# A change to a kernel

A Trainium2 kernel in raw Bass. Each change is traced through the code before it is run; then its result is given, and at the end why.

## The inputs

From the reference program:

~~~python
D_MODEL = 2048
BATCH = 1
SEQ = 512
DEPTH = 1
GRID_W = 64
CTX_LEN = 256
MLA_HEADS = 8
MLA_NOPE = 128
MLA_ROPE = 64
MLA_QK_DIM = MLA_NOPE + MLA_ROPE
MLA_V = 128
MLA_Q_RANK = 512
MLA_KV_RANK = 256
NA_HEADS = 8
NA_HEAD_DIM = 128
NA_KH = 8
NA_KW = 16
MLA_OUT = MLA_HEADS * MLA_V
NA_WIDTH = NA_HEADS * NA_HEAD_DIM
MIX_WIDTH = MLA_OUT + NA_WIDTH
IN_MLA = MLA_Q_RANK + MLA_KV_RANK + MLA_ROPE
IN_WIDTH = IN_MLA + 3 * NA_WIDTH
N_EXPERTS = 16
EC_CAPACITY_FACTOR = 2
D_EXPERT = 1024
ROPE_THETA = 10000.0
EPS = 1e-6
Q_BLOCK = 128
N_MOD = 6
MLA_SCALE = MLA_QK_DIM ** -0.5
NA_SCALE = NA_HEAD_DIM ** -0.5
kernel_name = "hybrid_mla_natten_ec_moe_dit"
_drawn_inputs = setup_inputs
def setup_inputs(seed: int = 0) -> dict:
    key = jax.random.key(seed)
    ks = jax.random.split(key, 32)
    f32 = jnp.float32
    D = D_MODEL
    def nrm(k, shape, scale):
        return jax.random.normal(k, shape, f32) * scale
    def gain(k, shape):
        return 1.0 + 0.02 * jax.random.normal(k, shape, f32)
    return {
        "x": nrm(ks[0], (BATCH, SEQ, D), 1.0),
        "c": nrm(ks[1], (BATCH, D), 1.0),
        "ctx": nrm(ks[2], (BATCH, CTX_LEN, D), 1.0),
        "c_ctx": nrm(ks[3], (D,), 1.0),
        "w_mod": nrm(ks[4], (DEPTH, D, N_MOD * D), 0.5 * D ** -0.5),
        "b_mod": nrm(ks[5], (DEPTH, N_MOD * D), 0.01),
        "g_norm1": gain(ks[6], (DEPTH, D)),
        "w_in": nrm(ks[7], (DEPTH, D, IN_WIDTH), D ** -0.5),
        "g_qa": gain(ks[8], (DEPTH, MLA_Q_RANK)),
        "w_qb": nrm(ks[9], (DEPTH, MLA_Q_RANK, MLA_HEADS * MLA_QK_DIM), MLA_Q_RANK ** -0.5),
        "g_kva": gain(ks[10], (DEPTH, MLA_KV_RANK)),
        "w_kvb": nrm(ks[11], (DEPTH, MLA_KV_RANK, MLA_HEADS * (MLA_NOPE + MLA_V)), MLA_KV_RANK ** -0.5),
        "g_q_mla": gain(ks[12], (DEPTH, MLA_QK_DIM)),
        "g_k_mla": gain(ks[13], (DEPTH, MLA_QK_DIM)),
        "g_q_na": gain(ks[14], (DEPTH, NA_HEAD_DIM)),
        "g_k_na": gain(ks[15], (DEPTH, NA_HEAD_DIM)),
        "rpb_na": nrm(ks[16], (DEPTH, NA_HEADS, 2 * NA_KH - 1, 2 * NA_KW - 1), 0.1),
        "g_out_mla": gain(ks[17], (DEPTH, MLA_OUT)),
        "g_out_na": gain(ks[18], (DEPTH, NA_WIDTH)),
        "w_out": nrm(ks[19], (DEPTH, MIX_WIDTH, D), MIX_WIDTH ** -0.5),
        "g_norm2": gain(ks[20], (DEPTH, D)),
        "w_router": nrm(ks[21], (DEPTH, D, N_EXPERTS), D ** -0.5),
        "w_gate": nrm(ks[22], (DEPTH, N_EXPERTS, D, D_EXPERT), D ** -0.5),
        "w_up": nrm(ks[23], (DEPTH, N_EXPERTS, D, D_EXPERT), D ** -0.5),
        "w_down": nrm(ks[24], (DEPTH, N_EXPERTS, D_EXPERT, D), D_EXPERT ** -0.5),
    }
def setup_inputs(seed=0):
    import zlib
    import numpy as np
    out = dict(_drawn_inputs(seed))
    spreads = {}
    factors = {'b_mod': 3.359,
     'g_norm1': 8.0,
     'g_qa': 8.0,
     'g_kva': 8.0,
     'g_q_mla': 8.0,
     'g_k_mla': 8.0,
     'g_q_na': 8.0,
     'g_k_na': 8.0,
     'rpb_na': 8.0,
     'g_out_mla': 8.0,
     'g_out_na': 8.0,
     'g_norm2': 8.0}
    for name, (base, spread) in spreads.items():
        noise = np.random.default_rng([zlib.crc32(name.encode()), seed]).standard_normal(out[name].shape)
        drawn = base * np.exp(spread * noise) if base else spread * noise
        out[name] = __import__('jax').numpy.asarray(drawn.astype(out[name].dtype))
    for name, factor in factors.items():
        out[name] = (out[name] * factor).astype(out[name].dtype)
    return out
~~~

## The kernel

This version passes the check below. Parts that the changes do not touch are left out, as marked.

~~~python
from contextlib import ExitStack
import numpy as np
import concourse.bass as bass
from concourse import mybir
F32 = mybir.dt.float32
F32R = mybir.dt.float32r
U32 = mybir.dt.uint32
ALU = mybir.AluOpType
ACT = mybir.ActivationFunctionType
AX = mybir.AxisListType
P = 128
D = 2048
KD = D // P
SEQ = 512
CTX = 256
TOK = SEQ + CTX
LT = SEQ // P
AT = TOK // P
GRID_W = 64
ROWS = SEQ // GRID_W
HEADS = 8
NOPE = 128
ROPE = 64
QK = NOPE + ROPE
VD = 128
Q_RANK = 512
KV_RANK = 256
NA_D = 128
# ... lines 29 to 38 left out
NB = 512
MODB = D // NB
# ... lines 41 to 45 left out
KV_N = IN_MLA - Q_RANK
# ... lines 47 to 50 left out
MOD_RING = 6
# ... lines 52 to 56 left out
UNITS = 2 * LT
KQ = 4
N_BLOCKS = 6
W_KV = 4
W_NA = 8
# ... lines 62 to 71 left out
Q_ACC = first_acc(W_NA)
K_ACC = first_acc(W_NA + 8)
V_ACC = first_acc(W_NA + 16)
LAST_OF = {t - LT: t for t in range(LT)}
# ... lines 76 to 85 stand in the diff
        if first <= n < first + tiles_of(W_NA + 4 * b):
            return b, n - first
# ... lines 88 to 93 stand in the diff
def mod_schedule():
    total = sum(slot_time(s) for s in range(MOD_FIRST, MOD_LAST))
    done, at, plan = 0, 0.0, {}
# ... lines 97 to 99 left out
        plan[s] = list(range(done, upto))
# ... lines 101 to 107 left out
def mod_rows_before(mb):
    return sum(mod_is_row(i) for i in range(mb))
def mods_ended(s, lag):
    return [mb for mb in range(MODS) if MOD_SLOT[KD * mb + KD - 1] + lag == s]
PROJ_A = {1: 1, 3: 4, 5: 7}
PROJ_B = {0: 0, 1: 2, 2: 3, 3: 5, 4: 6, 5: 8, 6: 9}
# ... lines 114 to 138 stand in the diff
                plan.append(("split", 0, u))
# ... lines 140 to 146 stand in the diff
    if at < 0:
        return []
    steps = []
    if at % 2 == 0 and at // 2 < PREP:
        steps.append(("proj", 0, at // 2))
    i = (at - 3) // 2
    if at >= 3 and at % 2 == 1 and i < PREP:
        steps += [("norm", 0, i)] * (i >= LT) + [("prep_turn", 0, i)]
    return steps
def out_plan():
    plan, rows = [], 0
# ... lines 158 to 169 stand in the diff
        self.tensor = tensor
# ... lines 171 to 179 left out
def build_layer(nc, t, out):
    ctx = ExitStack()
    with ctx:
# ... lines 183 to 195 left out
        arena = Arena(sb("arena", [P, 194 * K]))
# ... lines 197 to 202 left out
        mod_a = [arena.take((96 + 8 * i) * K, KQ, NB) for i in range(MOD_RING)]
# ... lines 204 to 206 left out
        moda_sum = arena.take(184.5 * K, NB)
# ... lines 208 to 213 left out
        kpe_rot = arena.take(134 * K, AT, ROPE)
# ... lines 215 to 228 left out
        m_q2T = [arena.take(a + 2 * K, SEQ) for a in m_at]
        m_kT = [arena.take(a + 4 * K, TOK) for a in m_at]
        m_k2T = [arena.take(a + 7 * K, TOK) for a in m_at]
# ... lines 232 to 261 left out
        xsT = arena.take(144 * K, KD, P)
# ... lines 263 to 280 left out
        csil = sb("csil", [P, KD, 32])
# ... lines 282 to 284 left out
        mul2 = sb("mul2", [P, KD])
        shift2 = modcol2[:, 0:KD]
# ... lines 287 to 292 left out
        rope_t = sb("rope_t", [P, 2, ROPE])
# ... lines 294 to 317 left out
        SM = ps("SM", [P, 1024])
        SN = ps("SN", [P, 512])
        TM = ps("TM", [P, 1024])
        TN = ps("TN", [P, 512])
        MJ = ps("MJ", [P, 512])
        TR = ps("TR", [P, 512])
# ... lines 324 to 330 stand in the diff
        OT = (TM[:, 896:896 + P], TN[:, P:2 * P])
# ... lines 332 to 334 left out
        x_sq, x_add, ss_step, diag_set, rb_full, rb_copied = (
            sem(n) for n in ("x_sq", "x_add", "ss_step", "diag_set", "rb_full", "rb_copied"))
        ma_in = [sem(f"ma_in{i}") for i in range(MOD_RING)]
        ma_used, ma_sum, ma_col, ma_free = (sem(n) for n in ("ma_used", "ma_sum", "ma_col", "ma_free"))
        mul_set, h_part, hi_set, lo_set = (sem(n) for n in ("mul_set", "h_part", "hi_set", "lo_set"))
        wr_in = [sem(f"wr_in{i}") for i in range(3)]
        w_high, w_low, w_used = (sem(n) for n in ("w_high", "w_low", "w_used"))
        acc_full, acc_free, v_free = (sem(n) for n in ("acc_full", "acc_free", "v_free"))
        ss_done, kpe_g, ms_done, rs_done, nrm_done = (sem(n) for n in ("ss_done", "kpe_g", "ms_done", "rs_done", "nrm_done"))
        rope_part, kpe_done = sem("rope_part"), sem("kpe_done")
# ... lines 345 to 347 left out
        brow_in, mod_step, mc_full, mc_free, modrow_out = (sem(n) for n in ("brow_in", "mod_step", "mc_full", "mc_free", "modrow_out"))
        pads_set = sem("pads_set")
# ... lines 350 to 352 left out
        mj_full, mj_taken, mj_squared, m_msd, m_rsd, m_nrmd, m_rope = (
            sem(n) for n in ("mj_full", "mj_taken", "mj_squared", "m_msd", "m_rsd", "m_nrmd", "m_rope"))
# ... lines 355 to 358 left out
        pv_full, o_set, o_free, ot_full, mix_high, mix_low = (
            sem(n) for n in ("pv_full", "o_set", "o_free", "ot_full", "mix_high", "mix_low"))
        wo_in = [sem(f"wo_in{i}") for i in range(2)]
        wo_high, wo_low = sem("wo_high"), sem("wo_low")
        g_sum, g_msd, g_rsd = sem("g_sum"), sem("g_msd"), sem("g_rsd")
        xr_in, gate1_in, router_in = sem("xr_in"), sem("gate1_in"), sem("router_in")
        y_full, y_free, x1_add = sem("y_full"), sem("y_free"), sem("x1_add")
# ... lines 366 to 378 left out
        xt2_full, xt2_free = sem("xt2_full"), sem("xt2_free")
# ... lines 380 to 400 left out
        def _(sp):
            def load_w(w):
                if w >= 3:
                    wait_used(sp, w - 3)
                if w < W_KV:
                    src = t["w_qa"][w]
                elif w < W_NA:
                    src = t["w_kv"][w - W_KV]
                else:
                    src = t["w_na"][(w - W_NA) // 4, (w - W_NA) % 4]
                n = src.shape[1]
                sp.dma_start(w_raw[w % 3][:, 0:n], src).then_inc(wr_in[w % 3], 16)
            for kq in range(4):
                sp.dma_start(xT[:, 4 * kq:4 * kq + 4, :], t["tokens_t"][kq].rearrange("p (k n) -> p k n", n=TOK)).then_inc(tok_in[kq], 16)
            for pos, b in enumerate(MOD_ORDER):
                for kq in range(4):
                    n = 4 * pos + kq
# ... lines 418 to 424 stand in the diff
            def load_mod(m):
                mb, kq = m // 4, m % 4
                if m >= 2:
                    sp.wait_ge(mod_step, 4 * (m - 1))
                if mod_is_row(mb) and kq == 0:
                    if mb == 0:
                        sp.wait_ge(zeroed, 2)
                    else:
                        before = mb - 1 if mod_is_row(mb - 1) else MODB - 1
# ... lines 434 to 500 left out
            for p in range(2, 2 * MODB):
                sp.wait_ge(y_full, LT * (p - 1))
                load_w_out(p)
                if p >= 3 and p % 2:
                    nb = p // 2 - 1
# ... lines 506 to 511 left out
            sp.wait_ge(y_free, LT * 2 * MODB)
# ... lines 513 to 518 left out
            sp.wait_ge(sc_out, 32 * PAIRS + 32)
# ... lines 520 to 539 stand in the diff
            def three_passes(dst, k, tile, w, j, n, first, last):
                rows = slice(tile * P, (tile + 1) * P)
                cols = slice(j * n, (j + 1) * n)
# ... lines 543 to 585 stand in the diff
                    pe.wait_ge(tq_free, n)
                if n < LT:
                    src = [norm_q[n % 2][:, i * P:(i + 1) * P] for i in range(4)]
                elif n < Q_ACC:
                    src = [norm_kv[n % 2][:, i * P:(i + 1) * P] for i in range(2)]
                else:
                    src = [na_nrm[n % 2][:, i, :] for i in range(4)]
# ... lines 593 to 623 left out
            def turn_prep(g, i):
# ... lines 625 to 632 left out
                    pe.wait_ge(m_nrmd, AT * g + i - LT + 1)
# ... lines 634 to 641 stand in the diff
                    n = first_acc(w) + tile
                    if tile == 0:
                        pe.wait_ge(w_low, w + 1)
                    if w % 4 == 0 and n >= 6:
                        before = n - 6
                        if before < V_ACC:
                            pe.wait_ge(acc_free, before + 1)
                        else:
                            pe.wait_ge(v_free, before - V_ACC + 1)
                    cols = KV_N if w < W_NA else NB
                    for j in range(KQ):
                        k = 4 * (w % 4) + j
                        mm = three_passes(bank(n)[:, 0:cols], k, tile, w, j, cols, k == 0, k == KD - 1)
                    if w % 4 == 3:
# ... lines 656 to 665 stand in the diff
                        project_prep(g, i)
                    elif kind == "prep_turn":
                        turn_prep(g, i)
            def scores(h, u):
                n, tile, a = UNITS * h + u, u // 2, h % 2
# ... lines 671 to 676 stand in the diff
                    if n >= 2:
# ... lines 678 to 690 stand in the diff
                    pe.matmul(SN[:, 0:WIN], q, na_kT[a][:, tile * P:tile * P + WIN], start=True, stop=True)
                    mm = pe.matmul(SN[:, WIN:WIN + CTX], q, na_kT[a][:, NA_KEYS:NA_KEYS + CTX], start=True, stop=True)
                mm.then_inc(s_full, 1)
            def turn_probs(h, u):
                n = UNITS * h + u
                pe.wait_ge(exp_done, n + 1)
                if n >= 2:
                    pe.wait_ge(mix_low, n - 1)
                else:
                    pe.wait_ge(v_free, N_ACC - V_ACC - (1, 0)[n])
                src, dst, chunks = (probs_m, TM, AT) if u % 2 == 0 else (probs_n, TN, 4)
# ... lines 702 to 720 left out
            for kind, h, i in PLAN:
# ... lines 722 to 725 left out
                elif kind == "scores":
                    scores(h, i)
                elif kind == "turn":
                    turn_probs(h, i)
                elif kind == "pv":
# ... lines 731 to 744 stand in the diff
                    if p == 1 and i == HEADS - 1 and tile == 0:
                        pe.wait_ge(mix_low, UNITS * HEADS)
# ... lines 747 to 753 stand in the diff
                if r:
                    pe.wait_ge(xt_free, r)
                for i in range(4):
                    k = 4 * nb + i
                    mm = pe.transpose(TR[:, i * P:(i + 1) * P], x1[:, tile, k * P:(k + 1) * P], ident[:])
                mm.then_inc(xt_full, 1)
            def route(nb, tile):
# ... lines 761 to 779 left out
            def turn_aff(tile):
                pe.wait_ge(lg_aff, tile + 1)
                pe.wait_ge(y_free, LT * 2 * MODB - 4)
                if tile >= 2:
                    pe.wait_ge(at_free, tile - 1)
# ... lines 785 to 795 stand in the diff
                    route(a, tile)
                elif kind == "soft" and tile >= 1:
# ... lines 798 to 810 left out
            def gather(pair, q):
                if q == 0:
                    pe.wait_ge(member_set, pair + 1)
                    if pair:
                        pe.wait_ge(pay_set, 4 * pair)
# ... lines 816 to 822 stand in the diff
                    for tile in range(LT):
                        mm = pe.matmul(dst[:, i * P:(i + 1) * P], x1[:, tile, k * P:(k + 1) * P], member[:, tile, :],
# ... lines 825 to 831 stand in the diff
                    mm = pe.matmul(TR[0:CAP, 32:33 + N_EXP], member[:, tile, 64:64 + CAP], probs_r[:, tile, :],
                                   start=(tile == 0), stop=(tile == LT - 1))
                mm.then_inc(ix_full, 1)
            GU = [SM[:, 0:512], SM[:, 512:1024], TM[:, 0:512], TM[:, 512:1024]]
# ... lines 836 to 857 left out
            def down(pair, i):
# ... lines 859 to 868 left out
                                           w[:, 2 * j + e, b * NB:(b + 1) * NB], start=(f == 0), stop=(f == KF - 1))
# ... lines 870 to 883 stand in the diff
                if more:
                    gather(pair + 1, 0)
# ... lines 886 to 895 left out
        def _(sc):
# ... lines 897 to 906 left out
            def high(w):
                sc.wait_ge(wr_in[w % 3], 16 * (w // 3 + 1))
                if w >= 2:
                    wait_used(sc, w - 2)
                n = KQ * (Q_RANK if w < W_KV else KV_N if w < W_NA else NB)
                sc.activation(w_hi[w % 2][:, 0:n], w_raw[w % 3][:, 0:n], ACT.Copy).then_inc(w_high, 1)
# ... lines 913 to 925 stand in the diff
# ... lines 926 to 928 left out
                if n < LT:
                    sc.activation(junk_b, bank(n), ACT.Square, accum_out=qa_ss[:, n % 2:n % 2 + 1]).then_inc(ss_done, 1)
# ... lines 931 to 935 left out
                else:
                    for i in range(4):
                        last = sc.activation(junk_b[:, i * P:(i + 1) * P], bank(n)[:, i * P:(i + 1) * P], ACT.Square,
# ... lines 939 to 985 left out
            for s in range(S_FROM, S_TO):
                if 0 <= s < len(SLOTS):
                    w, tile = SLOTS[s]
                    if tile == 0 and w + 1 < NW:
                        high(w + 1)
                n = acc_at(s, 1)
                if n is not None and n < V_ACC:
# ... lines 993 to 1002 stand in the diff
# ... lines 1003 to 1047 left out
            def high_w_out(p, c):
                two = slice(2 * c, 2 * c + 2)
                if c == 0:
                    sc.wait_ge(wo_in[p % 2], 16 * (p // 2 + 1))
                    if p >= 2:
                        sc.wait_ge(y_full, LT * (p - 1))
                sc.activation(wo_hi[p % 2][:, two, :], wo_raw[p % 2][:, two, :], ACT.Copy).then_inc(wo_high, 1)
# ... lines 1055 to 1061 stand in the diff
                elif kind == "pv":
                    take_out(h, i)
                elif kind == "out_turn":
# ... lines 1065 to 1082 left out
            for kind, a, tile in OUT_PLAN:
                if kind == "project" and tile == 0 and 1 <= a < 2 * MODB - 1:
                    for c in range(SPLITS):
                        high_w_out(a + 1, c)
                elif kind == "x1_turn":
# ... lines 1088 to 1094 stand in the diff
            for tile in range(LT):
                sc.wait_ge(e_rsd, tile + 1)
                sc.activation(x1[:, tile, :], x1[:, tile, :], ACT.Copy, scale=e_rs[:, tile:tile + 1]).then_inc(x1_scaled, 1)
            for pair in range(PAIRS):
# ... lines 1099 to 1101 left out
                for b in range(2):
                    sc.activation(act[:, b * NB:(b + 1) * NB], SM[:, b * NB:(b + 1) * NB], ACT.Silu).then_inc(silu_done, 1)
        @block.gpsimd
        def _(po):
# ... lines 1106 to 1114 left out
            def rotate(dst, rows, tile, scratch, done, n0):
                half = ROPE // 2
                po.tensor_tensor(scratch[:, 0, :], rows, cos2[:, tile, :], ALU.mult).then_inc(done, 1)
                po.tensor_tensor(scratch[:, 1, 0:half], rows[:, half:ROPE], sin2[:, tile, 0:half], ALU.mult).then_inc(done, 1)
                po.tensor_tensor(scratch[:, 1, half:ROPE], rows[:, 0:half], sin2[:, tile, half:ROPE], ALU.mult).then_inc(done, 1)
                po.wait_ge(done, n0 + 3)
                return po.tensor_tensor(dst, scratch[:, 0, :], scratch[:, 1, :], ALU.add)
            def roots(n):
# ... lines 1123 to 1126 left out
                if n < LT:
                    po.tensor_scalar(qa_ms[:, one], qa_ss[:, one], 1.0 / Q_RANK, EPS, ALU.mult, ALU.add).then_inc(ms_done, 1)
                    po.wait_ge(ms_done, n + 1)
                    root(qa_ms[:, one], qa_rstd[:, one], rs_done)
                elif n < Q_ACC:
                    c, tile = 2 * (n % 2), n - LT
                    po.tensor_scalar(kpe_eps[:, tile:tile + 1], b_ss[:, c + 1:c + 2], 1.0 / QK, EPS, ALU.mult, ALU.add)
# ... lines 1134 to 1149 stand in the diff
                if i < LT:
                    one = slice(4 * (g % 2) + i, 4 * (g % 2) + i + 1)
                    po.tensor_scalar(q_ms[:, one], q_ss[:, one], 1.0 / QK, EPS, ALU.mult, ALU.add).then_inc(m_msd, 1)
# ... lines 1153 to 1155 left out
                    po.wait_ge(mj_taken, m + 1)
# ... lines 1157 to 1161 left out
                    rotate(tail, tail, i, rope_t, rope_part, 3 * (LT + r)).then_inc(m_rope, 1)
                else:
# ... lines 1164 to 1166 left out
                    po.tensor_scalar(k_ms[:, one], k_ss[:, one], 1.0 / QK, kpe_eps[:, i - LT:i - LT + 1], ALU.mult, ALU.add).then_inc(m_msd, 1)
                    po.wait_ge(m_msd, m + 1)
                    root(k_ms[:, one], k_rs[:, one], m_rsd)
# ... lines 1170 to 1188 stand in the diff
                        root_prep(g, i)
# ... lines 1190 to 1195 left out
            po.tensor_scalar(g_ms, g_ss, 1.0 / (HEADS * VD), EPS, ALU.mult, ALU.add).then_inc(g_msd, 1)
# ... lines 1197 to 1224 left out
        def _(ve):
# ... lines 1226 to 1231 left out
            ve.tensor_tensor(csil[:, :, 0:2].rearrange("p k c -> p c k"), ccol[:], cexp[:], ALU.mult).then_inc(c_sil, 1)
            for k in range(1, KD):
# ... lines 1234 to 1236 left out
                ve.tensor_tensor(sqsum, sqsum, sq[k % 2], ALU.add).then_inc(x_add, 1)
            def take_mod(pos):
# ... lines 1239 to 1256 stand in the diff
            for tile in range(AT):
# ... lines 1258 to 1260 left out
            def low(w):
                ve.wait_ge(w_high, w + 1)
                n = KQ * (Q_RANK if w < W_KV else KV_N if w < W_NA else NB)
                ve.tensor_tensor(w_lo[w % 3][:, 0:n], w_raw[w % 3][:, 0:n], w_hi[w % 2][:, 0:n].bitcast(F32), ALU.subtract).then_inc(w_low, 1)
            HALVES = ((0, SEQ), (SEQ, TOK))
            def apply_mod(kq):
# ... lines 1267 to 1272 left out
                if kq == 0:
                    ve.wait_ge(rb_copied, 1)
                for k in range(4 * kq, 4 * kq + 5):
# ... lines 1276 to 1280 left out
                    if j >= 4 * kq:
                        for c, (lo, hi) in enumerate(HALVES):
# ... lines 1283 to 1294 stand in the diff
            def normed(n):
# ... lines 1296 to 1298 left out
                if n < LT:
                    ve.wait_ge(rs_done, n + 1)
                    ve.tensor_scalar(norm_q[n % 2], bank(n), qa_rstd[:, one], None, ALU.mult).then_inc(nrm_done, 1)
# ... lines 1302 to 1331 left out
            def take_combined(mb):
# ... lines 1333 to 1337 left out
                else:
                    four = slice(4 * (mb - MODB), 4 * (mb - MODB) + 4)
                    ve.tensor_tensor(modcol2[:, four], MJ[:, 0:8:2], bcol2[:, four], ALU.add).then_inc(mc_free, 1)
            def take_prep(g, i):
                m = PREP * g + i
                ve.wait_ge(mj_squared, m + 1)
                if i < LT:
                    ve.tensor_tensor(m_nrm[:, i % 3, :], MJ[:, 0:QK], gq_b[:], ALU.mult).then_inc(mj_taken, 1)
                else:
                    if g or i >= LT + 2:
                        ve.wait_ge(m_nrmd, AT * g + max(i - LT - 1, 0))
# ... lines 1349 to 1354 stand in the diff
            def turned_prep(g, i):
                a = g % 2
                ve.wait_ge(tr_full, PREP * g + i + 1)
                if i < LT:
                    cols = slice(i * P, (i + 1) * P)
                    ve.tensor_copy(m_qT[a][:, cols], TR[:, 0:P])
                    ve.tensor_copy(m_q2T[a][0:ROPE, cols], TR[0:ROPE, P:2 * P]).then_inc(tr_free, 1)
                else:
                    cols = slice((i - LT) * P, (i - LT + 1) * P)
                    ve.tensor_scalar(m_kT[a][:, cols], TR[:, 0:P], gk_nope[:, 0:1], None, ALU.mult)
                    ve.tensor_copy(m_k2T[a][0:ROPE, cols], TR[0:ROPE, P:2 * P]).then_inc(tr_free, 1)
            ve.wait_ge(gains_set, 2)
            for s in range(S_FROM, S_TO):
                if 0 <= s < len(SLOTS):
                    w, tile = SLOTS[s]
                    if tile == 0 and w + 1 < NW:
                        low(w + 1)
                n = acc_at(s, 2)
                if n is not None and n < V_ACC:
# ... lines 1374 to 1380 stand in the diff
                        take_prep(g, i)
                    elif kind == "norm":
                        if i == LT:
                            ve.wait_ge(kpe_done, LT)
# ... lines 1385 to 1428 left out
            def low_w_out(p, c):
                two = slice(2 * c, 2 * c + 2)
                ve.wait_ge(wo_high, SPLITS * p + c + 1)
                ve.tensor_tensor(wo_lo[p % 2][:, two, :], wo_raw[p % 2][:, two, :], wo_hi[p % 2][:, two, :].bitcast(F32),
                                 ALU.subtract).then_inc(wo_low, 1)
            for kind, h, i in PLAN:
# ... lines 1435 to 1438 left out
                elif kind == "prep_turn":
                    turned_prep(h, i)
                elif kind == "scores":
# ... lines 1442 to 1448 stand in the diff
            ve.wait_ge(o_free, UNITS * HEADS)
            ve.tensor_reduce(g_ss, o_ss[:], AX.X, ALU.add).then_inc(g_sum, 1)
            ve.wait_ge(m_rope, LT * HEADS)
            ve.scalar_tensor_tensor(mul2[:], modcol2[:, KD:2 * KD], 1.0, g2[:], ALU.add, ALU.mult).then_inc(mul2_set, 1)
            ve.wait_ge(mul2_set, 1)
            ve.wait_ge(router_in, 16)
            ve.tensor_tensor(w_route, w_router, mul2[:].unsqueeze(2).broadcast_to([P, KD, N_EXP]), ALU.mult).then_inc(route_set, 1)
# ... lines 1456 to 1458 left out
            def residual(p, tile):
                n, group, nb = LT * p + tile, p % 2, p // 2
                cols = slice(nb * NB, (nb + 1) * NB)
# ... lines 1462 to 1499 left out
            def square_sum(tile):
# ... lines 1501 to 1507 stand in the diff
                        ve.tensor_copy(lbrow[:], MJ[0:1, 128:128 + N_EXP]).then_inc(lb_set, 1)
                    if tile == 0 and 1 <= a < 2 * MODB - 1:
                        for c in range(SPLITS):
# ... lines 1511 to 1551 left out
            def take_xsT(pair, q):
                ve.wait_ge(xt2_full, 4 * pair + q + 1)
# ... lines 1554 to 1562 stand in the diff
                if pair >= 2:
# ... lines 1564 to 1573 left out
            def scaled_rows(pair, half):
                ve.wait_ge(moe_used, PIECES * pair + KD + 4 * half + 4)
                for b in (2 * half, 2 * half + 1):
                    src = (SM, TM)[half][:, (b % 2) * NB:(b % 2 + 1) * NB]
# ... lines 1578 to 1697 left out
~~~

## The check

Each version is built for the chip and then run in the instruction-level simulator with its race detector on. The run must end, and the outputs must be finite and agree with the reference within bounds. A version can fail by a data race, a semaphore race, a deadlock, NaN or inf, wrong values, a read of memory that it has not written, or a refusal by the build. The simulator fills memory that was never written with NaN and refuses most reads of bytes that still belong to an earlier tile. The race detector takes semaphore waits and drains, with what follows from them, as order. Queue order serves between TensorE's matmuls and transposes, except in the row-tile case below; on another engine it does not order a compute instruction's write after an earlier compute instruction's read, whatever the distance. It also counts as data races, when nothing orders them, two engines on one PSUM bank and 32-partition quadrant, reads included; two matmuls from different row tiles of one tiling mode into one bank and quadrant; and two Pool instructions in which different Q7 cores both read or both write the same 16 partitions, the cores being counted from each operand's start partition. A wait on an engine's compute instruction covers its earlier compute instructions. Most reads of SBUF or PSUM bytes last written under another tensor's name are refused, padding included.

## Change 1, to the kernel above

~~~diff
--- before.py
+++ after.py
@@ -76,10 +76,19 @@
 for _s, (_w, _t) in enumerate(SLOTS):
     if _w % 4 == 3:
         LAST_OF[_s] = first_acc(_w) + _t
+SLOT_OF = {n: s for s, n in LAST_OF.items()}
 S_FROM, S_TO = -LT, len(SLOTS) + 5
+ROTATE_LAG = 9
 BLOCK_AT = [SLOTS.index((W_NA + 4 * b, 0)) for b in range(N_BLOCKS)]
 def acc_at(s, lag):
     return LAST_OF.get(s - lag)
+def turn_lag(n):
+    return 5 if n < Q_ACC else 3
+def turn_at(s, lag):
+    for n in (acc_at(s, lag + 3), acc_at(s, lag + 5)):
+        if n is not None and turn_lag(n) + lag == s - SLOT_OF[n]:
+            return n
+    return None
 def na_place(n):
     for b in range(N_BLOCKS):
         first = first_acc(W_NA + 4 * b)
@@ -88,6 +97,7 @@
     raise AssertionError(n)
 MODS = 16
 MOD_OPS = MODS * KD
+MOD_LAG = 4
 MOD_FIRST, MOD_LAST = 4, BLOCK_AT[5] - 6
 def slot_time(s):
     return 1.0 if SLOTS[s][0] < W_NA else 1.6
@@ -114,25 +124,29 @@
 TURNS = {1: (0,), 2: (1, 2), 3: (3,), 4: (4, 5), 5: (6,), 6: (7, 8), 7: (9,)}
 PREP = LT + AT
 SPLITS = 4
+PADS = 6
 def attention_plan():
     plan = []
     for h in range(HEADS):
         g = h + 1
         for u in range(UNITS):
             n = UNITS * h + u
+            turns = TURNS.get(u, ()) if g < HEADS else ()
             if g < HEADS and u in PROJ_A:
                 plan.append(("proj", g, PROJ_A[u]))
-            plan.append(("scores", h, u))
-            if g < HEADS:
-                plan += [("norm", g, i) for i in TURNS.get(u, ()) if i >= LT]
             if n >= 2:
                 plan.append(("pv", (n - 2) // UNITS, (n - 2) % UNITS))
+            plan += [("norm", g, i) for i in turns if i >= LT]
+            plan.append(("scores", h, u))
+            plan += [("prep_turn", g, i) for i in turns[:1]]
+            if n >= 3:
+                plan.append(("mix_low", (n - 3) // UNITS, (n - 3) % UNITS))
             if g < HEADS and u in PROJ_B:
                 plan.append(("proj", g, PROJ_B[u]))
-            if g < HEADS:
-                plan += [("prep_turn", g, i) for i in TURNS.get(u, ())]
             if n >= 1:
                 plan.append(("turn", (n - 1) // UNITS, (n - 1) % UNITS))
+            plan.append(("exp", h, u))
+            plan += [("prep_turn", g, i) for i in turns[1:]]
             if n >= 2:
                 plan.append(("out_turn", (n - 2) // UNITS, (n - 2) % UNITS))
             if h == 2 and u < SPLITS:
@@ -140,7 +154,8 @@
             if h == HEADS - 1 and u >= UNITS - SPLITS:
                 plan.append(("split", 1, u - UNITS + SPLITS))
     h, last = HEADS - 1, UNITS - 1
-    return plan + [("pv", h, last - 1), ("turn", h, last), ("out_turn", h, last - 1), ("pv", h, last), ("out_turn", h, last)]
+    return plan + [("pv", h, last - 1), ("mix_low", h, last - 2), ("turn", h, last), ("out_turn", h, last - 1), ("pv", h, last),
+                   ("mix_low", h, last - 1), ("out_turn", h, last), ("mix_low", h, last)]
 PLAN = attention_plan()
 def first_prep(s):
     at = s - BLOCK_AT[5]
@@ -158,12 +173,14 @@
     for n in range(8 * LT):
         plan.append(("project", n // LT, n % LT))
         for lag, kind in ((1, "x1_turn"), (2, "route")):
-            if n >= lag and (n - lag) // LT % 2:
+            if n >= lag and (n - lag) // LT % 2 and n - lag < 8 * LT - LT:
                 plan.append((kind, (n - lag) // LT // 2, (n - lag) % LT))
-        if plan[-1][0] == "route" and plan[-1][1] == MODB - 1:
-            plan.append(("soft", 0, plan[-1][2]))
+        if n >= 7 * LT:
+            before = n % LT - 1
+            plan += [("x1_turn", MODB - 1, before)] * (before >= 0) + [("project_on", n // LT, n % LT)]
+            plan += [("route", MODB - 1, before), ("soft", 0, before)] * (before >= 0) + [("project_end", n // LT, n % LT)]
     nb = MODB - 1
-    return plan + [("route", nb, LT - 2), ("x1_turn", nb, LT - 1), ("soft", 0, LT - 2), ("route", nb, LT - 1), ("soft", 0, LT - 1)]
+    return plan + [("x1_turn", nb, LT - 1), ("route", nb, LT - 1), ("soft", 0, LT - 1)]
 OUT_PLAN = out_plan()
 class Arena:
     def __init__(self, tensor):
@@ -324,7 +341,7 @@
         POOL6 = [SM[:, 0:512], SM[:, 512:1024], SN[:], TM[:, 0:512], TM[:, 512:1024], TN[:]]
         def bank(n):
             return POOL6[n % 6]
-        MODBANK, RSTD_BANK = POOL6[4], POOL6[5]
+        MODBANK, RSTD_BANK = (POOL6[4], POOL6[5]), POOL6[3]
         AFF = [POOL6[2], POOL6[3]]
         M_JUNK = MJ[:, 256:256 + QK]
         O = (TM[:, 768:768 + VD], TN[:, 0:VD])
@@ -418,7 +435,7 @@
                     if n >= MOD_RING:
                         sp.wait_ge(ma_used, n - MOD_RING + 1)
                     sp.dma_start(mod_a[n % MOD_RING], mod_piece(b, kq)).then_inc(ma_in[n % MOD_RING], 16)
-                if pos % 2:
+                if pos % 2 == 0:
                     load_w(pos // 2)
             load_w(4)
             sp.wait_ge(ma_used, 8 * MODB)
@@ -520,20 +537,21 @@
             sp.wait_ge(x1_out, 16 * X1_STORES)
         @block.tensor
         def _(pe):
-            def mod_block(pos):
-                if pos:
-                    pe.wait_ge(ma_sum, pos)
-                for kq in range(4):
-                    n = 4 * pos + kq
-                    pe.wait_ge(ma_in[n % MOD_RING], 16 * (n // MOD_RING + 1))
-                    for j in range(4):
-                        mm = pe.matmul(MODBANK[32 * j:32 * j + 32, :], csil[:, 4 * kq + j, :], mod_a[n % MOD_RING][:, j, :],
-                                       start=(kq == 0), stop=(kq == 3))
-                    mm.then_inc(ma_used, 1)
+            def mod_quarter(pos, kq):
+                n = 4 * pos + kq
+                if kq == 0 and pos >= 2:
+                    pe.wait_ge(ma_sum, pos - 1)
+                pe.wait_ge(ma_in[n % MOD_RING], 16 * (n // MOD_RING + 1))
+                for j in range(4):
+                    mm = pe.matmul(MODBANK[pos % 2][32 * j:32 * j + 32, :], csil[:, 4 * kq + j, :], mod_a[n % MOD_RING][:, j, :],
+                                   start=(kq == 0), stop=(kq == 3))
+                mm.then_inc(ma_used, 1)
             def mod_columns(pos):
                 pe.wait_ge(ma_sum, pos + 1)
                 if pos:
                     pe.wait_ge(ma_free, pos)
+                else:
+                    pe.wait_ge(ss_step, 4)
                 for i in range(4):
                     mm = pe.matmul(MJ[:, 2 * i:2 * i + 2], moda_sum[:, i * P:(i + 1) * P], sel[:], start=True, stop=True)
                 mm.then_inc(ma_col, 1)
@@ -543,43 +561,58 @@
                 pe.matmul(dst, h_hi[:, k, rows], w_hi[w % 2][:, cols], start=first, stop=False)
                 pe.matmul(dst, h_hi[:, k, rows], w_lo[w % 3][:, cols], start=False, stop=False)
                 return pe.matmul(dst, h_lo[:, k, rows], w_hi[w % 2][:, cols], start=False, stop=last)
-            def qa_quarter(kq):
-                pe.wait_ge(w_low, kq + 1)
+            def qa_step(k):
+                kq, j = k // 4, k % 4
+                if k == 0:
+                    pe.wait_ge(rb_copied, 1)
+                if j == 0:
+                    pe.wait_ge(w_low, kq + 1)
+                pe.wait_ge(lo_set, 2 * k + 2)
                 for tile in range(LT):
-                    for j in range(KQ):
-                        k = 4 * kq + j
-                        if tile == 0:
-                            pe.wait_ge(lo_set, 2 * k + 2)
-                        mm = three_passes(bank(tile), k, tile, kq, j, Q_RANK, k == 0, k == KD - 1)
-                    if kq == 3:
+                    mm = three_passes(bank(tile), k, tile, kq, j, Q_RANK, k == 0, k == KD - 1)
+                    if k == KD - 1:
                         mm.then_inc(acc_full, 1)
-                    elif tile == LT - 1:
-                        mm.then_inc(w_used, 1)
+                if j == 3 and kq < 3:
+                    mm.then_inc(w_used, 1)
             pe.wait_ge(half_set, 2)
             pe.wait_ge(c_sil, 1)
             pe.wait_ge(const_in, 16)
-            mod_block(0)
             pe.wait_ge(x_add, KD - 1)
             pe.matmul(RSTD_BANK, ones[:], sqsum[:, 0:SEQ], start=True, stop=True)
             pe.matmul(TR[:, 0:CTX], ones[:], sqsum[:, SEQ:TOK], start=True, stop=True).then_inc(ss_step, 1)
-            mod_columns(0)
+            mod_quarter(0, 0)
+            mod_quarter(0, 1)
             pe.wait_ge(ss_step, 2)
-            pe.wait_ge(ma_free, 1)
             for tile in range(AT):
                 mm = pe.matmul(MJ[:, 8 + tile:9 + tile], rowsum[0:1, tile * P:(tile + 1) * P], ones[0:1, 0:1], start=True, stop=True)
             mm.then_inc(ss_step, 1)
-            mod_block(1)
+            mod_quarter(0, 2)
+            mod_quarter(0, 3)
             for tile in range(AT):
                 pe.wait_ge(diag_set, tile + 1)
                 dst = RSTD_BANK[:, tile * P:(tile + 1) * P] if tile < LT else TR[:, (tile - LT) * P:(tile - LT + 1) * P]
                 pe.matmul(dst, ones[:], diag[tile % 2], start=True, stop=True).then_inc(rb_full, 1)
+            mod_columns(0)
+            for kq in range(4):
+                mod_quarter(1, kq)
             mod_columns(1)
-            for pos in range(2, 2 * MODB):
-                mod_block(pos)
+            for pos in range(2, 2 * MODB, 2):
+                k = 2 * pos - 4
+                mod_quarter(pos, 0)
+                mod_quarter(pos, 1)
+                qa_step(k)
+                mod_quarter(pos, 2)
+                qa_step(k + 1)
+                mod_quarter(pos, 3)
+                qa_step(k + 2)
+                mod_quarter(pos + 1, 0)
+                qa_step(k + 3)
                 mod_columns(pos)
-                if pos % 2 == 0:
-                    qa_quarter(pos // 2 - 1)
-            qa_quarter(3)
+                for kq in range(1, 4):
+                    mod_quarter(pos + 1, kq)
+                mod_columns(pos + 1)
+            for k in range(KD - 4, KD):
+                qa_step(k)
             def turn(n):
                 pe.wait_ge(nrm_done, n + 1)
                 if n:
@@ -634,8 +667,6 @@
                 pe.transpose(TR[:, 0:P], m_nrm[:, i % 3, 0:NOPE], ident[:])
                 pe.transpose(TR[0:ROPE, P:2 * P], m_nrm[:, i % 3, NOPE:QK], ident[:]).then_inc(tr_full, 1)
             pe.wait_ge(ma_free, 2 * MODB)
-            pe.wait_ge(lo_set, 2 * KD)
-            pe.wait_ge(rb_copied, 1)
             for s in range(S_FROM, S_TO):
                 if 0 <= s < len(SLOTS):
                     w, tile = SLOTS[s]
@@ -656,10 +687,10 @@
                         mm.then_inc(acc_full, 1)
                     elif tile == tiles_of(w) - 1:
                         mm.then_inc(w_used, 1)
-                n = acc_at(s, 3)
+                n = turn_at(s, 0)
                 if n is not None and n < V_ACC:
                     turn(n)
-                for mb in mods_ended(s, 1):
+                for mb in mods_ended(s, MOD_LAG):
                     combine(mb)
                 for kind, g, i in first_prep(s):
                     if kind == "proj":
@@ -671,6 +702,8 @@
                 cols = slice(tile * P, (tile + 1) * P)
                 if u == 0:
                     pe.wait_ge(tr_free, PREP * (h + 1))
+                    if h < 2:
+                        pe.wait_ge(pads_set, PADS * (h + 1))
                 if n < 2:
                     pe.wait_ge(v_free, N_ACC - V_ACC - (4, 3)[n])
                 if u % 2 == 0:
@@ -678,13 +711,11 @@
                         pe.wait_ge(exp_done, n - 1)
                     for lo, width in ((0, SEQ), (SEQ, CTX)):
                         pe.matmul(SM[:, lo:lo + width], m_qT[a][:, cols], m_kT[a][:, lo:lo + width], start=True, stop=False)
-                        mm = pe.matmul(SM[:, lo:lo + width], m_q2T[a][0:ROPE, cols], m_k2T[a][0:ROPE, lo:lo + width],
+                        mm = pe.matmul(SM[:, lo:lo + width], m_q2T[a][:, cols], m_k2T[a][:, lo:lo + width],
                                        start=False, stop=True)
                 else:
                     if u == 1:
                         pe.wait_ge(na_in[a], 112 * (h // 2 + 1))
-                        if h < 2:
-                            pe.wait_ge(pads_set, 4 * (h + 1))
                     if n >= 2:
                         pe.wait_ge(mx_done, n - 1)
                     q = na_qT[a][:, cols]
@@ -731,14 +762,15 @@
                     attend(h, i)
                 elif kind == "out_turn":
                     turn_out(h, i)
-            def project(p, tile):
+            def project(p, tile, steps):
                 n = LT * p + tile
-                if tile == 0:
-                    pe.wait_ge(wo_low, SPLITS * (p + 1))
-                if n >= 6:
-                    pe.wait_ge(y_free, n - 5)
+                if steps[0] == 0:
+                    if tile == 0:
+                        pe.wait_ge(wo_low, SPLITS * (p + 1))
+                    if n >= 6:
+                        pe.wait_ge(y_free, n - 5)
                 cols = slice(tile * P, (tile + 1) * P)
-                for i in range(KD // 2):
+                for i in steps:
                     k = (p % 2) * (KD // 2) + i
                     if p == 0 and i == HEADS - 1:
                         pe.wait_ge(mix_low, UNITS * i + 2 * tile + 1)
@@ -747,7 +779,8 @@
                     pe.matmul(bank(n), mix_hi[:, k, cols], wo_hi[p % 2][:, i, :], start=(i == 0), stop=False)
                     pe.matmul(bank(n), mix_hi[:, k, cols], wo_lo[p % 2][:, i, :], start=False, stop=False)
                     mm = pe.matmul(bank(n), mix_lo[:, k, cols], wo_hi[p % 2][:, i, :], start=False, stop=(i == KD // 2 - 1))
-                mm.then_inc(y_full, 1)
+                if steps[-1] == KD // 2 - 1:
+                    mm.then_inc(y_full, 1)
             def turn_x1(nb, tile):
                 r = LT * nb + tile
                 pe.wait_ge(x1_add, LT * (2 * nb + 1) + tile + 1)
@@ -785,11 +818,15 @@
                 pe.transpose(AFF[tile % 2][0:N_EXP, 0:P], probs_r[:, tile, 0:N_EXP], ident[:]).then_inc(at_full, 1)
             for kind, a, tile in OUT_PLAN:
                 if kind == "project":
-                    project(a, tile)
+                    project(a, tile, range(KD // 2) if a < 2 * MODB - 1 else range(4))
                     if (a, tile) == (1, 0):
                         shift_part()
                     if (a, tile) == (1, 1):
                         spread_shift()
+                elif kind == "project_on":
+                    project(a, tile, range(4, 7))
+                elif kind == "project_end":
+                    project(a, tile, range(7, 8))
                 elif kind == "x1_turn":
                     turn_x1(a, tile)
                 elif kind == "route":
@@ -816,7 +853,7 @@
                     else:
                         pe.wait_ge(x1_scaled, LT)
                 if 4 * pair + q >= 2:
-                    pe.wait_ge(xt2_free, 4 * pair + q - 1)
+                    pe.wait_ge(xt2_free, 16 * pair + 4 * (q - 1))
                 dst = (TR, MJ)[q % 2]
                 for i in range(4):
                     k = 4 * q + i
@@ -825,7 +862,7 @@
                                        start=(tile == 0), stop=(tile == LT - 1))
                 mm.then_inc(xt2_full, 1)
             def rows_of(pair):
-                pe.wait_ge(xt2_free, 4 * pair + 4)
+                pe.wait_ge(xt2_free, KD * (pair + 1))
                 for tile in range(LT):
                     pe.matmul(TR[:, 0:N_EXP + 1], member[:, tile, :], probs_r[:, tile, :], start=(tile == 0), stop=(tile == LT - 1))
                 for tile in range(LT):
@@ -870,14 +907,10 @@
                 mm.then_inc(moe_used, 1)
             for pair in range(PAIRS):
                 more = pair + 1 < PAIRS
-                if pair == 0:
-                    gather(0, 0)
-                    gather(0, 1)
                 for k in range(KD):
-                    if k % 4 == 0:
-                        pe.wait_ge(xt2_free, 4 * pair + k // 4 + 1)
-                        if pair == 0 and k // 4 in (1, 2):
-                            gather(0, k // 4 + 1)
+                    if pair == 0 and k in (0, 2, 6, 10):
+                        gather(0, (k + 2) // 4)
+                    pe.wait_ge(xt2_free, KD * pair + k + 1)
                     gate_up(pair, k)
                 if pair == 0:
                     rows_of(0)
@@ -913,13 +946,13 @@
             sc.wait_ge(rb_full, AT)
             sc.copy(rstd_b[:, 0:SEQ], RSTD_BANK)
             sc.copy(rstd_b[:, SEQ:TOK], TR[:, 0:CTX]).then_inc(rb_copied, 1)
+            high(0)
             for k in range(KD):
                 for c, (lo, hi) in enumerate(((0, SEQ), (SEQ, TOK))):
                     sc.wait_ge(h_part, 2 * k + c + 1)
                     sc.activation(h_hi[:, k, lo:hi], xT[:, k, lo:hi], ACT.Identity, bias=modcol[:, k, c:c + 1]).then_inc(hi_set, 1)
                 if k % 4 == 3:
-                    high(k // 4)
-            high(4)
+                    high(k // 4 + 1)
             def squares(n):
                 if n:
                     sc.wait_ge(ss_done, n)
@@ -993,10 +1026,10 @@
                     squares(n)
                 elif n is not None:
                     take_v(n)
-                n = acc_at(s, 4)
+                n = turn_at(s, 1)
                 if n is not None and n < V_ACC:
                     turned(n)
-                for mb in mods_ended(s, 3):
+                for mb in mods_ended(s, MOD_LAG + 2):
                     if mod_is_row(mb):
                         sc.wait_ge(mc_free, mb + 1)
                         r = mod_rows_before(mb)
@@ -1055,7 +1088,7 @@
             for kind, h, i in PLAN:
                 if kind == "proj":
                     square_prep(h, i)
-                elif kind == "scores":
+                elif kind == "exp":
                     softmax_exp(h, i)
                 elif kind == "turn":
                     take_turned(h, i)
@@ -1088,7 +1121,7 @@
                     take_x1(a, tile)
                 elif kind == "soft":
                     router_exp(tile)
-                if (kind, a) == ("project", 2 * MODB - 1):
+                if kind == "project_end":
                     sc.wait_ge(x1_add, LT * a + tile + 1)
                     sc.dma_start(by_tokens(out[0], tile, slice(D - NB, D)), x1[:, tile, D - NB:D]).then_inc(x1_out, 16)
             sc.wait_ge(x1_out, 16 * X1_STORES)
@@ -1134,16 +1167,16 @@
                     po.tensor_scalar(b_ms[:, one], b_ss[:, c:c + 1], 1.0 / KV_RANK, EPS, ALU.mult, ALU.add).then_inc(ms_done, 1)
                     po.wait_ge(ms_done, n + 1)
                     root(b_ms[:, one], b_rstd[:, one], rs_done)
-                    if tile < LT:
-                        po.wait_ge(kpe_g, tile + 1)
-                        if tile:
-                            po.wait_ge(kpe_done, tile)
-                        rotate(kpe_rot[:, tile, :], kpe_rot[:, tile, :], tile, rope_t, rope_part, 3 * tile).then_inc(kpe_done, 1)
                 else:
                     four = slice(4 * (n % 2), 4 * (n % 2) + 4)
                     po.tensor_scalar(n_ms[:, four], n_ss[:, four], 1.0 / NA_D, EPS, ALU.mult, ALU.add).then_inc(ms_done, 1)
                     po.wait_ge(ms_done, n + 1)
                     root(n_ms[:, four], n_rs[:, four], rs_done, 4)
+            def rotate_key(tile):
+                po.wait_ge(kpe_g, tile + 1)
+                if tile:
+                    po.wait_ge(kpe_done, tile)
+                rotate(kpe_rot[:, tile, :], kpe_rot[:, tile, :], tile, rope_t, rope_part, 3 * tile).then_inc(kpe_done, 1)
             def root_prep(g, i):
                 m = PREP * g + i
                 po.wait_ge(mj_squared, m + 1)
@@ -1170,19 +1203,26 @@
             def pads(a):
                 po.memset(na_kT[a][:, 0:HALO], 0.0).then_inc(pads_set, 1)
                 po.memset(na_kT[a][:, HALO + SEQ:NA_KEYS], 0.0).then_inc(pads_set, 1)
-                po.wait_ge(pads_set, 4 * a + 2)
+                po.wait_ge(pads_set, PADS * a + 2)
                 po.memset(na_v[a][0:HALO, 0, :], 0.0).then_inc(pads_set, 1)
-                po.wait_ge(pads_set, 4 * a + 3)
+                po.wait_ge(pads_set, PADS * a + 3)
                 po.memset(na_v[a][HALO:P, SEQ // P, :], 0.0).then_inc(pads_set, 1)
-                po.wait_ge(pads_set, 4 * a + 4)
+                po.wait_ge(pads_set, PADS * a + 4)
+                po.memset(m_q2T[a][ROPE:P, :], 0.0).then_inc(pads_set, 1)
+                po.memset(m_k2T[a][ROPE:P, :], 0.0).then_inc(pads_set, 1)
+                po.wait_ge(pads_set, PADS * a + 6)
             po.wait_ge(const_in, 16)
             po.tensor_copy(probs_r[:, :, N_EXP], token_no).then_inc(tokens_set, 1)
             for s in range(S_FROM, S_TO):
                 n = acc_at(s, 1)
                 if n is not None and n < V_ACC:
                     roots(n)
+                n = acc_at(s, ROTATE_LAG)
+                if n is not None and LT <= n < 2 * LT:
+                    rotate_key(n - LT)
                 if s == BLOCK_AT[5] - 1:
                     po.wait_ge(tq_full, V_ACC)
+                    po.wait_ge(mod_step, MOD_OPS)
                     pads(0)
                 for kind, g, i in first_prep(s):
                     if kind == "proj":
@@ -1239,18 +1279,16 @@
                 ve.wait_ge(ma_used, 4 * pos + 4)
                 if pos:
                     ve.wait_ge(ma_col, pos)
-                ve.tensor_copy(moda_sum, MODBANK).then_inc(ma_sum, 1)
+                ve.tensor_copy(moda_sum, MODBANK[pos % 2]).then_inc(ma_sum, 1)
             def mod_columns(pos):
                 b = MOD_ORDER[pos]
                 ve.wait_ge(ma_col, pos + 1)
                 ve.tensor_tensor(modcol[:, 4 * b:4 * b + 4, :], MJ[:, 0:8].rearrange("p (a b) -> p a b", b=2),
                                  bcol[:, 4 * b:4 * b + 4].unsqueeze(2).broadcast_to([P, 4, 2]), ALU.add).then_inc(ma_free, 1)
-            take_mod(0)
             ve.wait_ge(ss_step, 1)
             ve.tensor_copy(rowsum[0:1, 0:SEQ], RSTD_BANK[0:1, :])
             ve.tensor_copy(rowsum[0:1, SEQ:TOK], TR[0:1, 0:CTX]).then_inc(ss_step, 1)
             ve.wait_ge(const_in, 16)
-            mod_columns(0)
             ve.wait_ge(ss_step, 3)
             ve.tensor_scalar(x_ms, MJ[:, 8:8 + AT], 1.0 / D, EPS, ALU.mult, ALU.add).then_inc(ss_step, 1)
             ve.wait_ge(ss_step, 5)
@@ -1283,12 +1321,13 @@
                             ve.wait_ge(hi_set, 2 * j + c + 1)
                             ve.scalar_tensor_tensor(h_lo[:, j, lo:hi], xT[:, j, lo:hi], modcol[:, j, c:c + 1], h_hi[:, j, lo:hi].bitcast(F32),
                                                     ALU.add, ALU.subtract).then_inc(lo_set, 1)
-                low(kq)
-            for pos in range(1, 2 * MODB):
+            for pos in range(2 * MODB):
                 take_mod(pos)
                 mod_columns(pos)
                 if pos % 2:
                     apply_mod(pos // 2)
+                else:
+                    low(pos // 2)
             low(4)
             ve.tensor_scalar(gq_b[:], gq_b[:], MLA_SCALE, None, ALU.mult).then_inc(gains_set, 1)
             ve.tensor_scalar(gqn[:], gqn[:], NA_SCALE, None, ALU.mult).then_inc(gains_set, 1)
@@ -1349,6 +1388,7 @@
                     ve.tensor_copy(m_raw[:, i % 2, :], MJ[:, 0:NOPE]).then_inc(mj_taken, 1)
             def norm_prep(g, i):
                 ve.wait_ge(m_rsd, PREP * g + i + 1)
+                ve.wait_ge(mj_taken, PREP * g + i + 1)
                 one = k_rs[:, i % 2:i % 2 + 1]
                 ve.tensor_scalar(m_nrm[:, i % 3, 0:NOPE], m_raw[:, i % 2, :], one, None, ALU.mult)
                 ve.tensor_scalar(m_nrm[:, i % 3, NOPE:QK], kpe_rot[:, i - LT, :], one, None, ALU.mult).then_inc(m_nrmd, 1)
@@ -1374,7 +1414,7 @@
                     normed(n)
                 for j in MOD_AT.get(s, ()):
                     mod_op(j)
-                for mb in mods_ended(s, 2):
+                for mb in mods_ended(s, MOD_LAG + 1):
                     take_combined(mb)
                 for kind, g, i in first_prep(s):
                     if kind == "proj":
@@ -1442,7 +1482,7 @@
                     row_max(h, i)
                 elif kind == "turn":
                     take_turned(h, i)
-                elif kind == "out_turn":
+                elif kind == "mix_low":
                     low_out(h, i)
                 elif kind == "split":
                     low_w_out(h, i)
@@ -1501,7 +1541,7 @@
                 ve.wait_ge(e_sqd, LT * (MODB - 1) + tile + 1)
                 ve.tensor_reduce(e_sum[:, tile:tile + 1], e_ss[:, tile, :], AX.X, ALU.add).then_inc(e_sumd, 1)
             for kind, a, tile in OUT_PLAN:
-                if kind == "project":
+                if kind == ("project" if a < 2 * MODB - 1 else "project_end"):
                     residual(a, tile)
                     if (a, tile) == (1, 0):
                         ve.wait_ge(lb_full, 1)
@@ -1554,9 +1594,8 @@
                 src = (TR, MJ)[q % 2]
                 for i in range(4):
                     k = 4 * q + i
-                    last = ve.tensor_scalar(xsT[:, k, :], src[:, i * P:(i + 1) * P], mul2[:, k:k + 1], shift2[:, k:k + 1],
-                                            ALU.mult, ALU.add)
-                last.then_inc(xt2_free, 1)
+                    ve.tensor_scalar(xsT[:, k, :], src[:, i * P:(i + 1) * P], mul2[:, k:k + 1], shift2[:, k:k + 1],
+                                     ALU.mult, ALU.add).then_inc(xt2_free, 1)
             def take_rows(pair):
                 a = slice(pair % 2, pair % 2 + 1)
                 ve.wait_ge(ix_full, pair + 1)
~~~

### Trace

1. Hunks in order.
- Slot helpers: `SLOT_OF`, `turn_lag`, `turn_at`, `ROTATE_LAG = 9`, `MOD_LAG = 4`.
- `attention_plan`: new order, new kinds `exp` and `mix_low`, `PADS = 6`.
- `out_plan`: group 7 is split into `project`, `project_on` and `project_end`.
- PSUM: `MODBANK` becomes TM's second bank and TN; `RSTD_BANK` becomes TM's first.
- Loads: `load_w` runs at even `pos`.
- PE prologue: `mod_quarter`, `qa_step`, and a new `ss_step` wait. ACT's `high` and VE's `low` move.
- Scores: contraction over 128 rows; the `pads_set` wait moves to u = 0.
- MoE: `xt2_free` rises per k.
- Pool: `rotate_key`, and two more memsets per `pads`.
- VE: `mj_taken` wait in `norm_prep`; `low_out` on `mix_low`; `residual` on `project_end`.

2. Are the prologue banks safe? `MODBANK[pos % 2]` is rewritten at pos >= 2 after `ma_sum >= pos-1`. Pos 2 waits for 1, which is the copy of pos 0; pos 7 waits for 6, the copy of pos 5. `RSTD_BANK` is also `bank(3)`, and `qa_step(0)` waits `rb_copied`. The diagonal matmuls overwrite it after `ss_step >= 2`, VE's rowsum reads. Banks 4 and 5 are reused only after `ma_free >= 8`.

3. MJ: can `mod_columns(0)` write it while VE reads columns 8 to 13 for `x_ms`? PE waits `ss_step >= 4`, the increment on that very read. Later positions wait `ma_free >= pos`. The dropped `ma_free >= 1` wait held the rowsum matmuls behind VE's read of what `mod_columns(0)` wrote, and `mod_columns(0)` now comes later.

4. Does the prologue deadlock? VE runs take 0, low 0, take 1, apply 0, take 2, low 1, take 3, apply 1.
- PE at pos 2 needs `w_low 1` and `lo_set` 2 to 8 for k = 0 to 3. Both come before VE's take 2.
- ACT's `high(1)` needs load 1, which SP issues once `ma_used` reaches 6. PE reaches 8 before its pos 2 iteration.
- Middle trip: `high(2)` follows k = 7 and waits for weight 0, consumed at k = 3. Load 2 needs `ma_used` 14, quarter (3,1), after `mod_columns(2)`. VE's low 2 at pos 4 is then met.
- Load 3 follows n = 27, needing `ma_used` 22, quarter (5,1), and weight 0. `high(3)` needs weight 1, used at k = 7.
- Last: k = 12 to 15 need `w_low 4` from pos 6 and apply 3 from pos 7. PE has issued all 32 quarters by then.

`w_used` still rises for kq 0 to 2 and `acc_full` four times at k = 15.

5. Can `turn_at` lose a turn by returning only the first match? A collision needs an accumulator >= `Q_ACC` finishing two slots after one below it. Those are separated by three whole weights of slots, so none collides.

6. Does lag 5 lock with the two-slot `norm_q`? n = 0 to 3 have slots -4 to -1. VE reaches normed(2) at s = 0 and would need turn(0), PE's s = 1. PE's slots 0 and 1 project n = 4 and 5 without an `acc_free` wait. At s = 2, n = 6 needs `acc_free 1`, and normed(0) is past. For KV, slots 18 to 23, normed(6) at 22 needs turn(4) at PE 23; PE slot 26 needs release 7, normed(6), available by then. No cycle shows.

7. Suppose that, with `MOD_LAG` 4, VE sat at slot s, in the next block's first mod op, until PE's combine at s+4. PE's slot s+4 reuses a bank whose accumulator ended at s-2. VE normalises that one in slot s, ahead of `mod_op`. `low(w)` for that slot was issued at or before s. The last combine lands at or before `BLOCK_AT[5] - 3`, VE's take at -2 and ACT's at -1, before first_prep. The wait between that take and `project_prep`'s MJ write is in left-out lines.

8. Key rotation: slots 27 to 30 for four tiles. Each waits `kpe_g` and `rope_part` up to 3·tile+3, and all but the first wait `kpe_done`. The count matches the later base 3·(LT+r). It completes far before the `kpe_done >= LT` wait.

9. Do the 128-row score matmuls read unwritten rows? Rows 64 to 127 of `m_q2T[a]` and `m_k2T[a]` are zeroed by `pads(a)`; VE writes only `0:ROPE`. PE waits `pads_set` 6 at h = 0 and 12 at h = 1. The pads waits are 6a+2, +3, +4 and +6. Both new memsets start at partition 64, so they use the same cores, and the wait on 6a+4 precedes them while 6a+6 follows. `pads(0)` also waits `mod_step >= MOD_OPS` for the arena bytes. Addresses `m_at` and the place of `pads(1)` are left out.

10. Attention order, step n.
- PE: pv(n-2), scores(n), turn(n-1), out_turn(n-2). turn(n-1) waits `mix_low >= n-2`, and VE did mix_low(n-3), count n-2, earlier in the step. That needs ACT's out_turn(n-3) from step n-1.
- exp(n-1) is in step n-1, so `exp_done >= n` holds for turn(n-1).
- OT of unit n-2 is rewritten two units later, after that unit's `turn_probs` waited for its low part, so VE's later read is not overwritten or collided with.
- The tail supplies mix_low 61, 62, 63; turn(63) needs 62 counts and gets them.

11. `m_nrm` has three slots. norm 4 and 5 take 1 and 2 after turns 1 and 2 in u = 2. norm 6 takes 0 after turn 3; 7 and 8 follow turns 4 and 5; 9 follows 6. proj 3 at u = 2 takes 0 after turn 0 in u = 1. `m_raw`: proj 8 takes 0 after norm 6 in u = 5, and proj 9 takes 1 after norm 7. The added `mj_taken` wait orders the same-engine read of `m_raw`, which the Trainium skill (VectorE: DVE Perf Modes) says queue order and the drain do not make safe.

12. Output plan: the steps 0-3, 4-6 and 7 cover eight, with start at i = 0, stop and `y_full` at i = 7. Interleaved work uses TR, MJ and AFF, banks 2 and 3, while n = 28 to 31 use banks 4, 5, 0 and 1. `turn_aff` waits `y_free >= 28`, covering n = 27. x1_turn(3, t-1) needs residual t-1, done at the preceding `project_end`. ACT's store waits `x1_add` for its tile.

13. MoE: gathers at k = 0, 2, 6 and 10 give q = 0 to 3. k = 4 needs count 5 from q = 1, k = 8 from q = 2, k = 12 from q = 3. Gather 2 waits 4, gather 3 waits 8, and pair 1's q = 0 waits 12: all reads of the previous gather into that bank. `rows_of` waits 16 per pair.

14. Weighing: no printed line gives a fault. Riskiest is the new read of rows 64 to 127 in the second score matmul, closed by `pe.wait_ge(pads_set, PADS * (h + 1))` with the memsets. What remains open is arena overlap of the pads, including `pads(1)`, and hidden waits on MJ. The forecast is a pass.

Verdict before the run: it passes the check (chance of passing: 77 in 100).

### Result

The version passed the check. It also gave the right result on a Trainium2 chip.

## Why change 1 passed

A near version failed with a data race:

~~~text
RaceCondition: Single-core race (core 0)
READ(arena) without proper synchronization with prior op WRITE(arena) which is DVE instruction #555, but this READ is only synchronized with DVE instructions through #554.
Prior Instruction I-13224 : DVE TensorCopy wait:S[m_nrmd]>=6 out=[dt.float32@arena_set+49472:[[49664, 128], [1, 128]]] in=[dt.float32@MJ_set:[[512, 128], [1, 128]]]  update:S[mj_taken]++1
[cut]
~~~

From that version to this one:

~~~diff
--- before.py
+++ after.py
@@ -1389,4 +1389,5 @@
             def norm_prep(g, i):
                 ve.wait_ge(m_rsd, PREP * g + i + 1)
+                ve.wait_ge(mj_taken, PREP * g + i + 1)
                 one = k_rs[:, i % 2:i % 2 + 1]
                 ve.tensor_scalar(m_nrm[:, i % 3, 0:NOPE], m_raw[:, i % 2, :], one, None, ALU.mult)
~~~

The weak spot is `norm_prep` reading `m_raw`. The `tensor_copy` in `take_prep` writes it and raises `mj_taken`. `norm_prep` waited only on `m_rsd`. For keys, the printed part of Pool's `root_prep` waits `mj_squared` and `m_msd`, neither of which covers VectorE's copy. `attention_plan` now puts `("norm", g, i)` ahead of `("scores", h, u)`.

The near version lacks `ve.wait_ge(mj_taken, PREP * g + i + 1)`, the only line that differs. Its message blames a VectorE TensorCopy from MJ, 128 wide, waiting `m_nrmd` >= 6 and raising `mj_taken`. `AT * g + max(i - LT - 1, 0)` gives 6 for g = 1, i = 4 or 5. Two adjacent 128-element slots starting at 49472 would overrun the 49664-element row, so the slot is likely the second, i = 5. The reader is cut; likely it is `norm_prep`'s first `tensor_scalar`. In the plan, proj 5 comes at u = 3 and norm 5 at the head of u = 4.

In the kernel before change 1 `norm` followed `scores`, so VectorE had first gone through `row_max`, likely with a wait that covered the copy; its body is left out.

The rule is on the skill page on VectorE perf modes: the drain does not make a same-engine read-after-write safe. The message shows that the race detector enforces it.

The trace in hindsight. The forecast was right. Step 11 decided it: it named the added `mj_taken` wait, the `m_raw` read and the rule, although step 14 ranked the `pads_set` read as riskier. It did not say that moving `norm` ahead of `scores` made the wait necessary. Step 5 rests on the left-out order of `SLOTS`, and steps 7 and 9 say that MJ waits, `m_at` and the place of `pads(1)` are not printed. For this program the simulator result settles the check's side of the pad addresses, both `pads` calls and the hidden MJ waits; the chip gave the right result too.

To carry over. When a plan moves a VectorE read of a buffer ahead of other waiting work, check that some wait or an explicit drain still covers VectorE's own earlier write of that buffer; a semaphore raised by another engine counts only if its chain passes through that write or a later VectorE compute instruction or drain.
